# A change to a kernel

A Trainium2 kernel in raw Bass. Each change is traced through the code before it is run; then its result is given, and at the end why.

## The inputs

From the reference program:

~~~python
D_MODEL = 1024
BATCH = 1
SEQ = 512
DEPTH = 1
HEAD_DIM = 64
DIL_CONFIGS = ((128, 1), (512, 4), (2048, 16))
N_DIL_GROUPS = 3
DIL_HEADS = 4
DIL_WIDTH = DIL_HEADS * HEAD_DIM
MOBA_HEADS = 8
MOBA_WIDTH = MOBA_HEADS * HEAD_DIM
MOBA_BLOCK = 256
MOBA_TOPK = 3
MOBA_QCHUNK = 16
RMS_EPS = 1e-6
NEG_INF = -1e30
SPLIT_SIZES = (N_DIL_GROUPS * 3 * DIL_WIDTH, DIL_WIDTH, 3 * MOBA_WIDTH, MOBA_WIDTH, D_MODEL, D_MODEL)
IN_COLS = N_DIL_GROUPS * 3 * DIL_WIDTH + DIL_WIDTH + 4 * MOBA_WIDTH + 2 * D_MODEL
kernel_name = 'hybrid_dilated_moba_gated'
_drawn_inputs = setup_inputs
def setup_inputs(seed: int = 0) -> dict:
    key = jax.random.key(seed)
    ks = jax.random.split(key, 8)
    x = jax.random.normal(ks[0], (BATCH, SEQ, D_MODEL), jnp.float32)
    norm_g = 1.0 + 0.05 * jax.random.normal(ks[1], (DEPTH, D_MODEL), jnp.float32)
    w_in = jax.random.normal(ks[2], (DEPTH, D_MODEL, IN_COLS), jnp.float32) * D_MODEL ** -0.5
    b_merge = 0.1 * jax.random.normal(ks[3], (DEPTH, 2 * D_MODEL), jnp.float32)
    w_pa = jax.random.normal(ks[4], (DEPTH, DIL_WIDTH, D_MODEL), jnp.float32) * DIL_WIDTH ** -0.5
    w_pb = jax.random.normal(ks[5], (DEPTH, MOBA_WIDTH, D_MODEL), jnp.float32) * MOBA_WIDTH ** -0.5
    w_out = jax.random.normal(ks[6], (DEPTH, D_MODEL, D_MODEL), jnp.float32) * D_MODEL ** -0.5
    final_g = 1.0 + 0.05 * jax.random.normal(ks[7], (D_MODEL,), jnp.float32)
    return {'x': x, 'norm_g': norm_g, 'w_in': w_in, 'b_merge': b_merge,
            'w_pa': w_pa, 'w_pb': w_pb, 'w_out': w_out, 'final_g': final_g}
def setup_inputs(seed=0):
    import zlib
    import numpy as np
    out = dict(_drawn_inputs(seed))
    spreads = {}
    factors = {'norm_g': 3.942, 'b_merge': 8.0}
    for name, (base, spread) in spreads.items():
        noise = np.random.default_rng([zlib.crc32(name.encode()), seed]).standard_normal(out[name].shape)
        drawn = base * np.exp(spread * noise) if base else spread * noise
        out[name] = jnp.asarray(drawn.astype(out[name].dtype))
    for name, factor in factors.items():
        out[name] = (out[name] * factor).astype(out[name].dtype)
    return out
~~~

## The kernel

This version passes the check below. Parts that the changes do not touch are left out, as marked.

~~~python
from contextlib import ExitStack
import concourse.bass as bass
from concourse import mybir
import numpy as np
F32 = mybir.dt.float32
F32R = mybir.dt.float32r
I32 = mybir.dt.int32
ALU = mybir.AluOpType
ACT = mybir.ActivationFunctionType
AX = mybir.AxisListType
P = 128
SEQ = 512
D = 1024
TT = SEQ // P
KT_D = D // P
HD = 64
HU = 4
UW = HU * HD
EPS = 1e-6
BIG = 1e32
# ... lines 21 to 26 stand in the diff
DIL = [1, 4, 16]
C_A = NDIL * 3 * UW
# ... lines 29 to 37 left out
for u, kind in enumerate(UNITS):
# ... lines 39 to 50 left out
OPS = []
for kind, c in PARTS:
# ... lines 53 to 58 left out
for part in PARTS:
# ... lines 60 to 64 left out
for kind, c in LOADS[len(CHUNKS):]:
# ... lines 66 to 72 left out
for m in reversed(range(len(SPLITS))):
# ... lines 74 to 76 left out
    elif item[1] < 2:
# ... lines 78 to 80 left out
assert all(DUE[a] <= DUE[b] for a, b in zip(SPLITS, SPLITS[1:]))
def first_due(q):
# ... lines 83 to 89 stand in the diff
NWS = len(W_PLACES)
NWB = 5
# ... lines 92 to 94 left out
NRAW = 3
# ... lines 96 to 102 left out
LOAD_OF = {item: n for n, item in enumerate(LOADS)}
def step_kind(n):
    return CHUNKS[n // 2][0]
# ... lines 106 to 113 left out
def pbank(n):
    return n % 2
# ... lines 116 to 122 left out
    return sum(1 for m in range(n) if in_residues(m))
def taken_count(n):
    return sum(1 for m in range(n + 1)
               if m % 2 == n % 2 and not stacks(m) and not in_residues(m))
# ... lines 127 to 145 left out
    for i, (at, n) in enumerate(prow(kind)):
# ... lines 147 to 152 left out
    T_KEYS.append((sum(n for _, n in T_KEYS), max(SEQ - P * _kt, 256)))
# ... lines 154 to 169 left out
HEADS = []
# ... lines 171 to 173 left out
    x.n, x.unit, x.kind = h, h // HU, UNITS[h // HU]
    x.local, x.pair, x.part = h % HU, (h % HU) // 2, HD * (h % 2)
    x.fills, x.rows, x.blocks, x.minima = fills(x.kind), prow(x.kind), blocks(x.kind), minima(x.kind)
    x.s0, x.m0, x.t0 = _s, _m, _t
# ... lines 178 to 184 left out
assert TURN_BANK.index(2) % 2 == 0
# ... lines 186 to 188 left out
    return 6 * (h // HU + 1) + h % HU
# ... lines 190 to 201 stand in the diff
def gated_in(slot):
    return [n for n, g in enumerate(GATED) if g[0] == slot]
# ... lines 204 to 209 stand in the diff
        def sb(name, shape, dt, stack=top):
            return stack.enter_context(nc.sbuf_tensor(name, shape, dt))
        def sem(name):
            return top.enter_context(nc.semaphore(name))
        raw = sb("raw", [P, NRAW, KT_D * 256], F32)
        wstack = ExitStack()
# ... lines 216 to 224 left out
        o_dil = sb("o_dil", [P, NDIL, TT, UW], F32, ostack)
        with ExitStack() as stack:
            V_odd = sb("V_odd", [P, TT, UW], F32, stack)
# ... lines 228 to 240 left out
        ident = sb("ident", [P, P], F32)
# ... lines 242 to 265 left out
        astack = ExitStack()
# ... lines 267 to 269 left out
        with ExitStack() as stack:
            V_even = sb("V_even", [P, TT, UW], F32, stack)
            with ExitStack() as inner:
                fold_one = sb("fold_one", [P, 4, 256], F32, inner)
            ws_fifth = sb("ws_fifth", [P, 2, 512], F32R, stack)
        V_split_even = sb("V_split_even", [P, TT, HU, 2, HD], F32R, astack)
# ... lines 276 to 282 stand in the diff
            third_full = sb("third_full", [P, 512], F32, stack)
            third_parts = sb("third_parts", [P, 2, 512], F32R, stack)
        pT_hi = sb("pT_hi", [P, T_WIDE], F32R, astack)
        pT_lo = sb("pT_lo", [P, T_WIDE], F32R, astack)
        o_lows = sb("o_lows", [HD, SEQ], F32, astack)
        o_full = sb("o_full", [P, 4, SEQ], F32, astack)
        zf = sb("zf", [P, 6, SEQ], F32, astack)
        dil_T = sb("dil_T", [P, 2, SEQ], F32, astack)
# ... lines 291 to 293 left out
        gdif = sb("gdif", [P, NDIL * TT, NDIL, HU], F32, astack)
        gexp = sb("gexp", [P, NDIL * TT, NDIL, HU], F32, astack)
        gsum = sb("gsum", [P, NDIL * TT, NDIL, HU], F32, astack)
        gtot = sb("gtot", [P, NDIL * TT, HU], F32, astack)
        grec = sb("grec", [P, NDIL * TT, HU], F32, astack)
        coef = sb("coef", [P, NDIL * TT, HU], F32, astack)
        fmin = sb("fmin", [P, 2 * HU, TT], F32, astack)
        fsum = sb("fsum", [P, 2 * HU, TT], F32, astack)
# ... lines 302 to 308 stand in the diff
        t_two = sb("t_two", [P, 4, 2, 512], F32R)
        with ExitStack() as stack:
            gate_first = sb("gate_first", [P, 4, SEQ], F32, stack)
        merged_first = sb("merged_first", [P, 4, SEQ], F32R)
# ... lines 313 to 321 left out
        ps = top.enter_context(nc.psum_tensor("ps", [P, 8, 512], F32))
        def ybank(d):
            return TB if d == ND - 1 else SB
        SB, TB, PVB, MB = 2, 4, 6, 7
        TURN_BANKS = [TB, TB + 1, MB]
# ... lines 327 to 354 left out
        folds_out = [sem(f"folds_out{i}") for i in range(4)]
        wq_in = [sem(f"wq_in{i}") for i in range(2)]
        ws_ready = sem("ws_ready")
        ws_hi = sem("ws_hi")
# ... lines 359 to 364 stand in the diff
        third_out = [sem(f"third_out{i}") for i in range(2)]
# ... lines 366 to 391 left out
        folded_hi = sem("folded_hi")
        folded_lo = sem("folded_lo")
# ... lines 394 to 405 left out
        proj_taken = [sem(f"proj_taken{b}") for b in range(2)]
# ... lines 407 to 412 left out
        misc_taken = sem("misc_taken")
# ... lines 414 to 417 left out
        turned = sem("turned")
        turn_taken = [sem(f"turn_taken{b}") for b in range(3)]
        valued = sem("valued")
        v_split_hi = sem("v_split_hi")
        turned_hi = sem("turned_hi")
        frec_ready = sem("frec_ready")
        normed = sem("normed")
        o_lows_ready = sem("o_lows_ready")
        values_taken = sem("values_taken")
# ... lines 427 to 432 left out
        gexp_ready = sem("gexp_ready")
        coef_ready = sem("coef_ready")
        o_scaled = sem("o_scaled")
# ... lines 436 to 497 left out
        def fold_full(n):
            return fold_two[:, :, :] if n % 2 else fold_one[:, :, :]
# ... lines 500 to 551 left out
        def residue_order(kind, t):
            return t if kind in (BAND, FULL) else t.rearrange("p (i r) -> p r i", r=TT)
        def residue_major(kind, t):
            return t if kind in (BAND, FULL) else t.rearrange("p (r i) -> p r i", r=TT)
        def nmin(h, i, n=1):
            if h.unit < NDIL:
                return stats[:, i:i + n, 8 * h.unit + h.local]
            return fmin[:, h.n - NDIL * HU, i:i + n]
        def row_sum(h, i):
# ... lines 561 to 570 stand in the diff
        def halves(e):
            return slice(HD * e, HD * e + HD), slice(HD - HD * e, 2 * HD - HD * e)
        def before_in_place(n):
            last = HEADS[HU * (n // 6 - 1) + 2 * (n % 2) + 1]
            return last.s0 + len(last.fills)
        def turn_taken_wait(eng, fill):
            b = TURN_BANK[fill]
            eng.wait_ge(turn_taken[b], bank_turns(b, fill + 1))
# ... lines 579 to 589 left out
        def _(sp):
            for i in range(TT):
                sp.dma_start(xs[:, i, :], x_t[:, i, :]).then_inc(x_in[i], 16)
            def place_values(u):
                V = V_odd if u % 2 else V_even
# ... lines 595 to 604 left out
                    heads = KTs[:, 2 * j + e, :, :].bitcast(F32)
                    sp.dma_start(heads[other, :, :], heads[same, :, :]).then_inc(k_copied[j], 16)
# ... lines 607 to 613 stand in the diff
                    sp.wait_ge(folds_out[k], 16)
                else:
# ... lines 616 to 621 stand in the diff
            def load_fold(m):
                sp.dma_start(folded[:, m, :, :, :].rearrange("p e k c -> p (e k c)").bitcast(F32),
                             folds_dram[:, m, :]).then_inc(folds_in[m], 16)
            for n, (k, c) in enumerate(LOADS):
# ... lines 626 to 646 left out
                elif k == "y":
                    at = P * c
                    dst = slot[:, 0:6 * P].rearrange("p (k c) -> p k c", k=6)
                    sp.dma_start(dst[:, 0:2, :], w_pa_t[:, :, at:at + P]).then_inc(s, 16)
                    sp.dma_start(dst[:, 2:6, :], w_pb_t[:, :, at:at + P]).then_inc(s, 16)
                else:
                    dst = slot.rearrange("p (k c) -> p k c", k=KT_D)
                    if n == 0:
                        at = CHUNKS[c][1]
                        sp.dma_start(dst[:, :, 0:P], w_in_t[:, :, at:at + P]).then_inc(first_half_in[0], 16)
                        sp.dma_start(dst[:, :, P:256], w_in_t[:, :, at + P:at + 256]).then_inc(first_half_in[1], 16)
# ... lines 658 to 669 stand in the diff
                    sp.wait_ge(scored, _s)
                    for m in (1, 0, 2):
                        load_fold(m)
                if (k, c) == ("r", 0):
                    sp.wait_ge(valued, NH)
                    load_fold(3)
            sp.wait_ge(masked, _s)
            sp.dma_start(fg[:, :], final_g.partition_broadcast(P)).then_inc(fg_in, 16)
# ... lines 678 to 696 left out
        def _(pool):
# ... lines 698 to 728 left out
            link(nc.gpsimd.affine_select(out=d_quad[:], in_=d_quad[:], compare_op=ALU.is_ge, fill=BIG, base=0,
# ... lines 730 to 735 stand in the diff
            pool.wait_ge(first_half_in[0], 16)
            nc.gpsimd.tensor_copy(hi[:, low_k, :], src[:, low_k, :]).then_inc(first_hi, 1)
            pool.wait_ge(first_hi, 1)
            nc.gpsimd.tensor_tensor(lo[:, low_k, :], src[:, low_k, :], hi[:, low_k, :].bitcast(F32),
                                    ALU.subtract).then_inc(first_lo, 1)
            nc.gpsimd.tensor_copy(hi[:, high_k, :], src[:, high_k, :]).then_inc(hi_ready, 1)
            pool.wait_ge(hi_ready, 1)
            nc.gpsimd.tensor_tensor(lo[:, high_k, :], src[:, high_k, :], hi[:, high_k, :].bitcast(F32),
                                    ALU.subtract).then_inc(lo_ready, 1)
            pool.wait_ge(first_half_in[1], 16)
            src, kt = raw_half(1)
            nc.gpsimd.tensor_copy(ring(w_hi, 1, kt), src).then_inc(hi_ready, 1)
            def normalise(h):
                pool.wait_ge(frec_ready, h.n - NDIL * HU + 1)
                for i, (at, n) in enumerate(h.rows):
                    row = probs[:, h.n % 2, at:at + n]
                    nc.gpsimd.tensor_tensor(row, row, frec[:, h.n - NDIL * HU, i:i + 1].broadcast_to([P, n]),
# ... lines 753 to 758 stand in the diff
                nc.gpsimd.tensor_tensor(o, o, c.unsqueeze(2).broadcast_to([P, TT * HU, HD]),
# ... lines 760 to 766 stand in the diff
                if item[0] == "wo":
                    k = item[1]
                    nc.gpsimd.tensor_tensor(wo("lo", k), raw_out(k), wo("hi", k).bitcast(F32),
                                            ALU.subtract).then_inc(lo_ready, 1)
# ... lines 771 to 773 left out
                nc.gpsimd.tensor_tensor(slot_of(w_lo, o), op_source(item), slot_of(w_hi, o).bitcast(F32),
                                        ALU.subtract).then_inc(lo_ready, 1)
            def third_sum(k):
                pool.wait_ge(wq_in[k % 2], 16 * (k // 2 + 1))
# ... lines 778 to 784 stand in the diff
                pool.wait_ge(third_hi, k + 1)
                hi, lo = (third_place(k)[:, e, :] for e in range(2))
                nc.gpsimd.tensor_tensor(lo, third_full[:, :], hi.bitcast(F32), ALU.subtract).then_inc(third_lo, 1)
            def add_to(dst, src, done):
                nc.gpsimd.tensor_tensor(dst, dst, src, ALU.add).then_inc(done, 1)
            def weigh(i, e, done):
                cols = res(i)[:, 512 * e:512 * e + 512]
                nc.gpsimd.tensor_tensor(cols, cols, fg[:, 512 * e:512 * e + 512], ALU.mult).then_inc(done, 1)
# ... lines 793 to 836 left out
        def _(pe):
# ... lines 838 to 867 left out
            def step_pieces(n):
# ... lines 869 to 891 left out
                def value_rows(i, ks):
                    t = 2 * (n % 2) + i
                    for k in ks:
# ... lines 895 to 899 left out
                        last = pe.matmul(o, hh, wl, start=False, stop=(k == KT_D - 1))
                    if i == 1 and ks[-1] == KT_D - 1:
                        last.then_inc(projected, 1)
# ... lines 903 to 906 left out
                first = pieces[0]
# ... lines 908 to 922 stand in the diff
                if f == 0:
                    pe.wait_ge(k_copied[h.pair], 32 * (h.unit + 1))
                    pe.wait_ge(stacked, q_stacks_before(q_step) + h.local % 2 + 1)
# ... lines 926 to 928 left out
                for i, at, k0, nk in h.fills[f][2]:
                    rows = slice(P * i, P * i + P)
                    if h.kind in RESIDUE:
                        last = pe.matmul(bank[:, at:at + 2 * nk].rearrange("p (a c) -> p a c", a=2),
# ... lines 933 to 958 left out
            def values(h):
# ... lines 960 to 965 left out
                else:
                    for j in range(2):
                        proj_taken_wait(pe, unit_step(h.unit, "v", j))
                if h.kind == FULL:
                    if h.n == NDIL * HU:
                        pe.wait_ge(zeros_ready, 2)
                    for kt, (at, n) in enumerate(T_KEYS):
                        for t in (pT_hi, pT_lo):
                            last = pe.matmul(ps[:, PVB, SEQ - n:SEQ],
                                             split_values(h.unit)[:, kt, h.local, :, :].rearrange("p a c -> p (a c)"),
                                             t[:, at:at + n], start=(kt == 0 and t is pT_hi),
# ... lines 977 to 982 stand in the diff
                    for b, kt in mine:
                        last = pe.matmul(ps[:, PVB, HD * i:HD * i + HD], probsT[:, P * b:P * b + P],
                                         V[:, kt, HD * h.local:HD * h.local + HD],
                                         start=((b, kt) == mine[0]), stop=((b, kt) == mine[-1]))
                last.then_inc(valued, 1)
            for s in range(NS):
                score, turn = [], []
                if s in SCORES:
                    h = HEADS[SCORES[s]]
                    score = [lambda h=h, f=f: scores(h, f) for f in range(len(h.fills))]
                if s in TURNS:
# ... lines 994 to 1000 stand in the diff
                if score:
# ... lines 1002 to 1004 left out
                for i, piece in enumerate(pieces):
# ... lines 1006 to 1011 left out
            def product(o):
                _, q, p = OPS[o]
# ... lines 1014 to 1118 left out
        def _(act):
# ... lines 1120 to 1128 left out
            def split_high(item):
# ... lines 1130 to 1132 left out
                if item[0] == "wo":
# ... lines 1134 to 1141 left out
                    nc.scalar.copy(wo("hi", m), raw_out(m)).then_inc(hi_ready, 1)
# ... lines 1143 to 1145 left out
                o = OP_OF[item]
                slot_free_wait(act, o)
# ... lines 1148 to 1159 stand in the diff
                nc.scalar.copy(ws_place(j)[:, 0, :], ps[:, MB, :]).then_inc(ws_hi, 1)
            def ws_store(j):
                act.wait_ge(ws_lo, j + 1)
                act.dma_start(wsums_dram[:, W_KEPT[j % 3], j // 3, :, :].rearrange("p e c -> p (e c)"),
                              ws_place(j).rearrange("p e c -> p (e c)").bitcast(F32)
                              ).then_inc(ws_out[j % NWB], 16)
            def third_high(k):
                act.wait_ge(third_ready, k + 1)
                if k > 1:
# ... lines 1169 to 1174 stand in the diff
                act.dma_start(wsums_dram[:, 2, k, :, :].rearrange("p e c -> p (e c)"),
                              third_place(k).rearrange("p e c -> p (e c)").bitcast(F32)
                              ).then_inc(third_out[k % 2], 16)
# ... lines 1178 to 1219 left out
            def take_step(n):
# ... lines 1221 to 1223 left out
                if kind in ("k", "q", "v"):
# ... lines 1225 to 1227 left out
                    if kind in "kq":
                        for e in range(2):
                            same, _ = halves(e)
                            dst = KTs[same, 2 * j + e, 0, :] if kind == "k" else QTs[same, 2 * j + e, :]
                            nc.scalar.activation(residue_major(UNITS[u], dst), residue_order(UNITS[u], src[same, :]),
# ... lines 1233 to 1246 stand in the diff
                                           src).then_inc(v_rows_ready, 1)
                elif kind == "z":
                    act.wait_ge(projected, n + 1)
                    nc.scalar.activation(zf[:, n - NZ0, :], src, ACT.Tanh, scale=0.5).then_inc(z_tanh, 1)
                elif kind in ("ra", "rb"):
                    act.wait_ge(projected, n + 1)
                    b = kind == "rb"
                    act.wait_ge(turned, _t)
                    nc.scalar.activation(gate(b, 0, j), src, ACT.Tanh, scale=0.5,
                                         bias=hbias[:, 8 * b + j:8 * b + j + 1]).then_inc(proj_taken[pbank(n)], 1)
            def take_turns(h):
                for f in range(h.tfills):
                    if h.kind == FULL:
                        act.wait_ge(turned, h.t0 + f + 1)
                        act.wait_ge(valued, h.n)
# ... lines 1262 to 1264 left out
                        src, dst = ps[:, TURN_BANKS[f], 0:n], turned_columns(pT_hi, f)
# ... lines 1266 to 1271 stand in the diff
                            act.wait_ge(valued, h.n)
                        n = P * len(h.blocks[4 * f:4 * f + 4])
                        nc.scalar.copy(probsT[:, 512 * f:512 * f + n],
                                       ps[:, TB, 0:n]).then_inc(turn_taken[0], 1)
            def exps(h, between):
                for i, (at, n) in enumerate(h.rows):
# ... lines 1278 to 1282 left out
                    if i == 1:
# ... lines 1284 to 1292 stand in the diff
                act.wait_ge(exp_ready, TT * HU * (g + 1))
                cols = slice(8 * g, 8 * g + 8)
                act.dma_start(by_position(g)[:, :, cols], stats[:, :, cols]).then_inc(stats_out, 16)
            def load_stats():
                act.wait_ge(stats_out, 16 * NDIL)
                for g in range(NDIL):
                    dst = stats3[:, TT * g:TT * g + TT, :, :].rearrange("p n g c -> p n (g c)")
                    act.dma_start(dst, by_position(g)).then_inc(stats_in, 16)
# ... lines 1301 to 1315 left out
            for s in range(NS):
# ... lines 1317 to 1338 left out
                for n in gated_in(s - 2):
                    _, w, c = GATED[n]
                    if n == 0:
                        act.wait_ge(misc_ready, len(MISC))
                    if w == "a":
                        act.wait_ge(dil_gated, c + 1)
                    else:
# ... lines 1346 to 1352 stand in the diff
                    take_o_lows(HEADS[VALUES[s]])
                if s in TURNS:
                    take_turns(HEADS[TURNS[s]])
                if s == COEF - 1:
# ... lines 1357 to 1427 left out
        def _(dve):
# ... lines 1429 to 1470 left out
            def stack_parts(n):
                unit = UNITS[n // 6]
                for e in range(2):
# ... lines 1474 to 1476 left out
                    if step_kind(n) == "q":
                        hi, lo = (residue_major(unit, QTs[rows, 2 * (n % 2) + e, :]) for rows in (same, other))
                        nc.vector.scalar_tensor_tensor(out=lo, in0=src, scalar=HD ** -0.5,
                                                       in1=hi.bitcast(F32), op0=ALU.mult,
                                                       op1=ALU.subtract).then_inc(stacked, 1)
                    else:
                        hi, lo = (residue_major(unit, KTs[same, 2 * (n % 2) + e, part, :]) for part in range(2))
                        nc.vector.tensor_tensor(lo, src, hi.bitcast(F32), ALU.subtract).then_inc(k_low, 1)
            def take_step(n):
# ... lines 1486 to 1492 stand in the diff
                                            hi.bitcast(F32), ALU.subtract).then_inc(proj_taken[pbank(n)], 1)
                elif kind == "z":
                    z = zf[:, n - NZ0, :]
# ... lines 1496 to 1512 stand in the diff
            def gate_moba(c):
                dve.wait_ge(values_taken, NDIL * HU + 2 * c + 2)
                proj_taken_wait(dve, NZ0 + 2 + c)
                z = zf[:, 2 + c, :]
                nc.vector.tensor_tensor(z, o_full[:, c, :], z, ALU.mult).then_inc(moba_gated, 1)
# ... lines 1518 to 1521 left out
            def gated_lows(n):
                _, w, c = GATED[n]
                t = c if w == "a" else 2 + c
                dve.wait_ge(gated_hi, n + 1)
                nc.vector.tensor_tensor(gat_lo[:, t, :], zf[:, t, :], gat_hi[:, t, :].bitcast(F32),
                                        ALU.subtract).then_inc(gated_lo, 1)
# ... lines 1528 to 1534 stand in the diff
                            src = src.rearrange("p (a c) -> p a c", a=2)
# ... lines 1536 to 1541 stand in the diff
                            dve.wait_ge(valued, h.n)
                        n = P * len(h.blocks[4 * f:4 * f + 4])
                        nc.vector.tensor_copy(probsT[:, 512 * f:512 * f + n],
                                              ps[:, TB + 1, 0:n]).then_inc(turn_taken[1], 1)
            def mask_fill(h, f):
                lo, hi, _ = h.fills[f]
                dve.wait_ge(scored, h.s0 + f + 1)
                if h.n >= 2 and f == 0:
                    last = HEADS[h.n - 2]
                    dve.wait_ge(turned, last.t0 + last.tfills)
                at = pfill(h.kind, f)
                dst = probs[:, h.n % 2, at + lo:at + hi]
                if h.kind in RESIDUE:
                    dist = (d_quad if h.kind == QUAD else d_hex)[:, :].unsqueeze(1).broadcast_to([P, 2, P])
                    dst = dst.rearrange("p (i c) -> p i c", i=2)
# ... lines 1557 to 1574 left out
            def softmax_in(h, between):
                k = 0
                for f in range(len(h.fills)):
                    mask_fill(h, f)
                    if f == min(1, len(h.fills) - 1):
                        between()
                    while k < len(h.minima) and h.minima[k][2] < f:
                        min_rows(h, k)
                        k += 1
                while k < len(h.minima):
# ... lines 1585 to 1597 stand in the diff
                dve.wait_ge(stats_in, 16 * NDIL)
                m = [stats3[:, :, g, 0:HU] for g in range(NDIL)]
                link(nc.vector.tensor_tensor(gmin[:], m[0], m[1], ALU.min))
                link(nc.vector.tensor_tensor(gmin[:], gmin[:], m[2], ALU.min))
                nc.vector.tensor_tensor(gdif[:], gmin[:].unsqueeze(2).broadcast_to([P, NDIL * TT, NDIL, HU]),
                                        stats3[:, :, :, 0:HU], ALU.subtract).then_inc(gdif_ready, 1)
            def coef_end():
                dve.wait_ge(gexp_ready, 1)
                link(nc.vector.tensor_tensor(gsum[:], gexp[:], stats3[:, :, :, HU:2 * HU], ALU.mult))
                link(nc.vector.tensor_tensor(gtot[:], gsum[:, :, 0, :], gsum[:, :, 1, :], ALU.add))
                link(nc.vector.tensor_tensor(gtot[:], gtot[:], gsum[:, :, 2, :], ALU.add))
                link(nc.vector.reciprocal(grec[:], gtot[:]))
                for g in range(NDIL):
                    r = slice(TT * g, TT * g + TT)
                    nc.vector.tensor_tensor(coef[:, r, :], gexp[:, r, g, :], grec[:, r, :],
                                            ALU.mult).then_inc(coef_ready, 1)
            def merge(d):
                c, j = d // 2, d % 2
                ga, gb_ = (gate(b, c, j) for b in range(2))
                dve.wait_ge(consumed, OP_OF[("y", d, 1)] + 1)
                if c == 0:
# ... lines 1619 to 1629 left out
                nc.vector.tensor_tensor(merged_part("lo", d), ps[:, ybank(d), :], merged_part("hi", d).bitcast(F32),
                                        ALU.subtract).then_inc(mrg_lo_ready, 1)
# ... lines 1632 to 1677 left out
            def fold(n):
# ... lines 1679 to 1693 left out
                elif n == 2:
                    dve.wait_ge(folded_lo, 1)
                    add(hi[0], hi[2], ALU.subtract, 1)
                    add(out, lo[0], ALU.add, 2)
                    add(out, lo[2], ALU.subtract, 3)
                else:
                    dve.wait_ge(folded_lo, 2)
# ... lines 1701 to 1707 stand in the diff
                _, q, p = OPS[o]
# ... lines 1709 to 1788 left out
                nc.vector.tensor_tensor(ms_part(n, "lo", c), ms_bank(n, c), ms_part(n, "hi", c).bitcast(F32),
                                        ALU.subtract).then_inc(ms_lo, 1)
# ... lines 1791 to 1795 left out
            for s in range(NS):
# ... lines 1797 to 1800 left out
                for n in gated_in(s - 1):
                    _, w, c = GATED[n]
                    (gate_dilated if w == "a" else gate_moba)(c)
# ... lines 1804 to 1813 stand in the diff
                    coef_end()
                if s in VALUES:
                    take_values(HEADS[VALUES[s]])
                if s in SCORES and HEADS[SCORES[s]].kind == FULL:
                    recips(HEADS[SCORES[s]])
# ... lines 1819 to 1947 left out
~~~

## The check

Each version is built for the chip and then run in the instruction-level simulator with its race detector on. The run must end, and the outputs must be finite and agree with the reference within bounds. A version can fail by a data race, a semaphore race, a deadlock, NaN or inf, wrong values, a read of memory that it has not written, or a refusal by the build. The simulator fills memory that was never written with NaN and refuses most reads of bytes that still belong to an earlier tile.

## Change 1, to the kernel above

~~~diff
--- before.py
+++ after.py
@@ -21,6 +21,7 @@
 BAND, QUAD, HEX, FULL = range(4)
 UNITS = [BAND, QUAD, HEX, FULL, FULL]
 RESIDUE = (QUAD, HEX)
+SPLIT = (BAND, FULL)
 NU = len(UNITS)
 NH = NU * HU
 NDIL = 3
@@ -83,7 +84,9 @@
     return OP_OF[("r", q, 0)] - AHEAD
 FOLD_SLOTS = [2, 3, 4, 10]
 FOLD_COUNT = [0, 3, 5, 8, 10]
-FOLD_STORES = [7, 8, 9, 9]
+FOLD_STORES = [6, 7, 8, 9]
+EARLY_AT = [0, 1, 2, 2]
+COEF_LOAD = 18
 W_PLACES = [(12, 1), (13, 1), (14, 1), (15, 1), (16, 0), (16, 1), (17, 1), (18, 1), (19, 1), (20, 1), (21, 1), (22, 0)]
 W_END = (22, 1)
 W_KEPT = [0, 1, 3]
@@ -190,12 +193,10 @@
 SCORES = {scores_slot(h): h for h in range(NH)}
 TURNS = {scores_slot(h) + 1: h for h in range(NH)}
 VALUES = {scores_slot(h) + 2: h for h in range(NH)}
-MISC = []
 COEF = scores_slot(NDIL * HU - 1) + 2
 COEF_END = COEF + 5
-SCALED = [COEF + 6, COEF + 6, COEF + 7]
-NTURN = 2
-MISC += [(COEF + 7 + 2 * g + c, (c, g)) for g in range(NTURN) for c in range(2)]
+SCALED = [COEF + 8, COEF + 6, COEF + 7]
+MISC = [(COEF_END + 1, "coef")] + [(COEF + 9 + c, c) for c in range(2)]
 LAST_MISC = scores_slot(NH - 1) + 2
 GATED = [(LAST_MISC, "a", 0), (LAST_MISC, "b", 0), (LAST_MISC, "b", 1),
          (LAST_MISC + 1, "a", 1), (LAST_MISC + 1, "b", 2), (LAST_MISC + 1, "b", 3)]
@@ -204,6 +205,7 @@
 def hybrid_layer_program(nc, x, norm_g, w_in, b_merge, w_pa, w_pb, w_out, final_g, out):
     stats_dram = nc.dram_tensor("stats_by_position", (SEQ, NDIL * 8), F32, kind="Internal").ap()
     folds_dram = nc.dram_tensor("folds", (P, 4, 2048), F32, kind="Internal").ap()
+    coef_dram = nc.dram_tensor("coef_by_head", (2, 2, SEQ), F32, kind="Internal").ap()
     wsums_dram = nc.dram_tensor("output_weight_sums", (P, 4, 4, 2, 512), F32, kind="Internal").ap()
     top = ExitStack()
     with top:
@@ -276,7 +278,10 @@
         with ExitStack() as stack:
             probsT = sb("probsT", [P, 7 * P], F32, stack)
             early = ExitStack()
-            folded_early = sb("folded_early", [P, 4, 2, 4, 256], F32R, early)
+            folded_early = sb("folded_early", [P, 3, 2, 4, 256], F32R, early)
+            band_hi = sb("band_hi", [P, 8 * P], F32R, early)
+            band_lo = sb("band_lo", [P, 8 * P], F32R, early)
+            band_lows = sb("band_lows", [HD, SEQ], F32, early)
             early.close()
             wq_raw = sb("wq_raw", [P, 2, 2, D], F32, stack)
             ws_parts = sb("ws_parts", [P, 3, 2, 512], F32R, stack)
@@ -302,7 +307,9 @@
         frec = sb("frec", [P, 2 * HU, TT], F32, astack)
         with ExitStack() as stack:
             V_rows = sb("V_rows", [P, TT, UW], F32, stack)
-        third_again = sb("third_again", [P, 2, 512], F32R, astack)
+        with ExitStack() as stack:
+            third_again = sb("third_again", [P, 2, 512], F32R, stack)
+        coef_rows = sb("coef_rows", [P, 2, SEQ], F32, astack)
         astack.close()
         hstack.close()
         t_three = sb("t_three", [P, 4, 2, 512], F32R)
@@ -359,6 +366,9 @@
         ws_lo = sem("ws_lo")
         ws_out = [sem(f"ws_out{i}") for i in range(NWB)]
         zeros_ready = sem("zeros_ready")
+        band_zeros = sem("band_zeros")
+        coef_out = sem("coef_out")
+        coef_in = sem("coef_in")
         third_ready = sem("third_ready")
         third_hi = sem("third_hi")
         third_lo = sem("third_lo")
@@ -561,10 +571,18 @@
             if h.unit < NDIL:
                 return stats[:, i, 8 * h.unit + HU + h.local:8 * h.unit + HU + h.local + 1]
             return fsum[:, h.n - NDIL * HU, i:i + 1]
+        BAND_PIECES = [[(0, 512, 0)], [(0, 256, 512), (256, P, 896)]]
+        BAND_HIGHS = 3 * HU
+        def band_out(c):
+            return o_dil[:, BAND, :, :].rearrange("p t c -> p (t c)")[:, SEQ * c:SEQ * c + SEQ]
+        def coef_turned():
+            return gdif[0:TT * HU, :, :, :].rearrange("p n g h -> p (n g h)")[:, 0:P]
+        def lows_count(h):
+            return h.n + 1 if h.kind == BAND else h.n - NDIL * HU + HU + 1
         def split_values(u):
             return V_split_odd if u % 2 else V_split_even
         def v_steps_before(n):
-            return sum(1 for m in range(n) if step_kind(m) == "v" and UNITS[m // 6] == FULL)
+            return sum(1 for m in range(n) if step_kind(m) == "v" and UNITS[m // 6] in SPLIT)
         def turned_columns(t, f):
             t = t[:, T_FILL * f:T_FILL * f + T_FILL]
             return t if f < 2 else t.rearrange("p (a b c) -> p a b c", a=2, b=2)[:, :, 0, :]
@@ -607,7 +625,7 @@
             def store_fold(m):
                 sp.wait_ge(folded_lo, m + 1)
                 sp.dma_start(folds_dram[:, m, :],
-                             folded_early[:, m, :, :, :].rearrange("p e k c -> p (e k c)").bitcast(F32)
+                             folded_early[:, EARLY_AT[m], :, :, :].rearrange("p e k c -> p (e k c)").bitcast(F32)
                              ).then_inc(folds_out[m], 16)
             def load_output_weights(k):
                 if k < 2:
@@ -616,6 +634,16 @@
                     sp.wait_ge(ws_ready, 3 * (k - 1))
                     sp.wait_ge(third_ready, k - 1)
                 sp.dma_start(wq_raw[:, k % 2, :, :], w_out_t[:, :, k, :]).then_inc(wq_in[k % 2], 16)
+            def place_coef():
+                sp.wait_ge(misc_taken, 1)
+                rows = coef_dram.rearrange("c e (t s) -> (c e t) s", t=TT)
+                sp.dma_start(rows, coef_turned()).then_inc(coef_out, 16)
+                sp.wait_ge(coef_out, 16)
+                sp.wait_ge(third_out[1], 32)
+                for c in range(2):
+                    for e in range(2):
+                        sp.dma_start(coef_rows[HD * e:HD * e + HD, c, :],
+                                     coef_dram[c, e, :].partition_broadcast(HD)).then_inc(coef_in, 16)
             def load_sum(n, t):
                 sp.dma_start(t[:, :, :, :].rearrange("p k e c -> p (k e c)").bitcast(F32),
                              wsums_dram[:, n, :, :, :].rearrange("p k e c -> p (k e c)")).then_inc(t_in[n], 16)
@@ -658,12 +686,14 @@
                     else:
                         at = CHUNKS[c][1] if k == "w" else (C_RA, C_RB)[SEVEN[c][0]] + 256 * SEVEN[c][1]
                         sp.dma_start(dst, w_in_t[:, :, at:at + 256]).then_inc(s, 16)
-                if n in FOLD_STORES:
+                if n in FOLD_STORES[:3]:
                     store_fold(FOLD_STORES.index(n))
                 if n in W_LOADS:
                     load_output_weights(W_LOADS.index(n))
                 if n == FOLD_STORES[3]:
                     store_fold(3)
+                if n == COEF_LOAD:
+                    place_coef()
                 if n == len(CHUNKS) - 1:
                     for m in range(4):
                         sp.wait_ge(folds_out[m], 16)
@@ -730,6 +760,8 @@
                                          pattern=[[-1, P]], channel_multiplier=1))
             nc.gpsimd.iota(d_hex[:].bitcast(I32), [[-1, P]], base=0, channel_multiplier=1).then_inc(consts_ready, 1)
             pool.wait_ge(consts_ready, 2)
+            for t in (band_hi, band_lo):
+                nc.gpsimd.tensor_scalar(t[:, 6 * P:7 * P], ident[:], 0.0, None, ALU.mult).then_inc(band_zeros, 1)
             src, kt = raw_half(0)
             hi, lo = ring(w_hi, 0, kt), ring(w_lo, 0, kt)
             low_k, high_k = slice(0, FIRST_K), slice(FIRST_K, KT_D)
@@ -753,6 +785,13 @@
                                             ALU.mult).then_inc(normed, 1)
             def scale_group(g):
                 pool.wait_ge(values_taken, HU * (g + 1))
+                if g == BAND:
+                    pool.wait_ge(coef_in, 64)
+                    out_rows = o_dil[:, BAND, :, :].rearrange("p t c -> p (t c)")
+                    nc.gpsimd.tensor_tensor(dil_T[:, :, :].rearrange("p c s -> p (c s)"), out_rows,
+                                            coef_rows[:, :, :].rearrange("p c s -> p (c s)"),
+                                            ALU.mult).then_inc(o_scaled, 1)
+                    return
                 pool.wait_ge(coef_ready, NDIL)
                 o = o_dil[:, g, :, :].rearrange("p t (h c) -> p (t h) c", c=HD)
                 c = coef[:, TT * g:TT * g + TT, :].rearrange("p t h -> p (t h)")
@@ -760,7 +799,7 @@
                                         ALU.mult).then_inc(o_scaled, 1)
             def add_residue_groups():
                 quad, hexa = (o_dil[:, g, :, :].rearrange("p t c -> p (t c)") for g in (QUAD, HEX))
-                pool.wait_ge(o_scaled, NDIL)
+                pool.wait_ge(o_scaled, NDIL - 1)
                 nc.gpsimd.tensor_tensor(quad, quad, hexa, ALU.add).then_inc(o_scaled, 1)
             def split_low(item):
                 pool.wait_ge(hi_ready, split_count(item))
@@ -778,7 +817,7 @@
                 if k:
                     pool.wait_ge(third_lo, k)
                 else:
-                    pool.wait_ge(folds_out[3], 16)
+                    pool.wait_ge(valued, HU)
                 nc.gpsimd.tensor_tensor(third_full[:, :], wq(k, 1, 1), wq(k, 0, 1),
                                         ALU.subtract).then_inc(third_ready, 1)
             def third_low(k):
@@ -908,15 +947,21 @@
                 pieces[0] = lambda: (start(), first())
                 return pieces
             misc_begun, third_begun = [0], [0]
-            def turn_misc(m, c, g):
+            def turn_misc(m, at):
                 if m:
                     pe.wait_ge(misc_taken, m)
                 if third_begun[0]:
                     pe.wait_ge(turn_taken[2], third_begun[0])
                 misc_begun[0] += 1
-                pe.wait_ge(o_scaled, 1 if g == BAND else NDIL + 1)
-                for t in range(TT):
-                    last = pe.transpose(ps[:, MB, P * t:P * t + P], o_dil[:, g, t, P * c:P * c + P], ident[:, :])
+                if at == "coef":
+                    pe.wait_ge(coef_ready, 1)
+                    last = pe.transpose(ps[0:TT * HU, MB, 0:P], coef[:, 0:TT, :].rearrange("p t h -> p h t"),
+                                        ident[:, :])
+                else:
+                    pe.wait_ge(o_scaled, NDIL)
+                    for t in range(TT):
+                        last = pe.transpose(ps[:, MB, P * t:P * t + P], o_dil[:, QUAD, t, P * at:P * at + P],
+                                            ident[:, :])
                 last.then_inc(misc_ready, 1)
             def scores(h, f):
                 q_step = unit_step(h.unit, "q", h.pair)
@@ -977,6 +1022,18 @@
                                              stop=(kt == TT - 1 and t is pT_lo))
                     last.then_inc(valued, 1)
                     return
+                if h.kind == BAND:
+                    if h.n == 0:
+                        pe.wait_ge(band_zeros, 2)
+                    for kt in (0, 2, 1, 3):
+                        at = P * min(kt, TT - 2)
+                        for t in (band_hi, band_lo):
+                            last = pe.matmul(ps[:, PVB, at:at + 2 * P],
+                                             split_values(h.unit)[:, kt, h.local, :, :].rearrange("p a c -> p (a c)"),
+                                             t[:, 2 * P * kt:2 * P * kt + 2 * P], start=(kt in (0, 2) and t is band_hi),
+                                             stop=(kt == TT - 1 and t is band_lo))
+                    last.then_inc(valued, 1)
+                    return
                 V = V_odd if h.unit % 2 else V_even
                 for i in range(TT):
                     mine = [(b, kt) for b, (q, kt, _) in enumerate(h.blocks) if q == i]
@@ -994,7 +1051,7 @@
                     h = HEADS[TURNS[s]]
                     turn = [lambda h=h, f=f: turns(h, f) for f in range(h.tfills)]
                 between = score[:2]
-                misc = [lambda m=m, at=at: turn_misc(m, *at) for m, (slot, at) in enumerate(MISC) if slot == s]
+                misc = [lambda m=m, at=at: turn_misc(m, at) for m, (slot, at) in enumerate(MISC) if slot == s]
                 value = [lambda: values(HEADS[VALUES[s]])] if s in VALUES else []
                 between += misc + value if score else [lambda: None] * 3 * len(value) + value + misc
                 between += score[2:] + turn
@@ -1148,12 +1205,15 @@
                 nc.scalar.copy(slot_of(w_hi, o), op_source(item)).then_inc(hi_ready, 1)
             def fold_high(n):
                 act.wait_ge(folded_full, FOLD_COUNT[n + 1])
-                nc.scalar.copy(folded_early[:, n, 0, :, :], fold_full(n)).then_inc(folded_hi, 1)
+                if n == 3:
+                    act.wait_ge(folds_out[2], 16)
+                nc.scalar.copy(folded_early[:, EARLY_AT[n], 0, :, :], fold_full(n)).then_inc(folded_hi, 1)
             def ws_high(j):
                 if j == 0:
                     act.wait_ge(folded_lo, 4)
-                elif 2 <= j < NWB:
-                    act.wait_ge(folds_out[2 + (j == 4)], 16)
+                    act.wait_ge(valued, HU)
+                elif j == 2:
+                    act.wait_ge(folds_out[3], 16)
                 elif j >= NWB:
                     act.wait_ge(ws_out[j % NWB], 16 * (j // NWB))
                 act.wait_ge(ws_ready, j + 1)
@@ -1169,6 +1229,8 @@
                     act.wait_ge(third_out[k % 2], 16 * (k // 2))
                 elif k:
                     act.wait_ge(v_placed, 16 * TT * 2)
+                else:
+                    act.wait_ge(values_taken, HU)
                 nc.scalar.copy(third_place(k)[:, 0, :], third_full[:, :]).then_inc(third_hi, 1)
             def third_store(k):
                 act.wait_ge(third_lo, k + 1)
@@ -1233,14 +1295,13 @@
                                                  ACT.Copy,
                                                  scale=HD ** -0.5 if kind == "q" else 1.0).then_inc(split_hi, 1)
                     else:
-                        if UNITS[u] == FULL:
-                            act.wait_ge(valued, HU * (u - 1))
+                        if UNITS[u] in SPLIT:
+                            if u:
+                                act.wait_ge(valued, HU * (u - 1))
+                            elif j:
+                                act.wait_ge(folded_lo, 3)
                             nc.scalar.copy(split_values(u)[:, 2 * j:2 * j + 2, :, 0, :],
                                            src.rearrange("p (t h c) -> p t h c", t=2, h=HU)).then_inc(v_split_hi, 1)
-                        elif UNITS[u] == BAND:
-                            V = V_odd if u % 2 else V_even
-                            nc.scalar.copy(V[:, 2 * j:2 * j + 2, :].rearrange("p t c -> p (t c)"),
-                                           src).then_inc(proj_taken[pbank(n)], 1)
                         else:
                             act.wait_ge(v_placed, 16 * TT * (u - 1))
                             nc.scalar.copy(V_rows[:, 2 * j:2 * j + 2, :].rearrange("p t c -> p (t c)"),
@@ -1266,6 +1327,13 @@
                         if f == 2:
                             src = src.rearrange("p (a c) -> p a c", a=2)
                         nc.scalar.copy(dst, src).then_inc(turned_hi, 1)
+                    elif h.kind == BAND:
+                        act.wait_ge(turned, h.t0 + f + 1)
+                        if h.n:
+                            act.wait_ge(valued, h.n)
+                        for at, n, to in BAND_PIECES[f]:
+                            nc.scalar.copy(band_hi[:, to:to + n],
+                                           ps[:, TURN_BANKS[f], at:at + n]).then_inc(turned_hi, 1)
                     elif (h.t0 + f) % 2 == 0:
                         act.wait_ge(turned, h.t0 + f + 1)
                         if h.n:
@@ -1284,9 +1352,9 @@
                         between()
             def take_o_lows(h):
                 act.wait_ge(valued, h.n + 1)
-                if h.n > NDIL * HU:
+                if h.n:
                     act.wait_ge(values_taken, h.n)
-                nc.scalar.copy(o_lows[:, :], ps[HD:2 * HD, PVB, :]).then_inc(o_lows_ready, 1)
+                nc.scalar.copy(band_lows[:, :] if h.kind == BAND else o_lows[:, :], ps[HD:2 * HD, PVB, :]).then_inc(o_lows_ready, 1)
             def by_position(g):
                 return stats_dram.rearrange("(n p) c -> p n c" if DIL[g] == 1 else "(p n) c -> p n c", p=P)
             def store_stats(g):
@@ -1346,7 +1414,7 @@
                         act.wait_ge(moba_gated, c + 1)
                     t = c if w == "a" else 2 + c
                     nc.scalar.copy(gat_hi[:, t, :], zf[:, t, :]).then_inc(gated_hi, 1)
-                lows_due = s in VALUES and HEADS[VALUES[s]].kind == FULL
+                lows_due = s in VALUES and HEADS[VALUES[s]].kind in SPLIT
                 if s in SCORES:
                     exps(HEADS[SCORES[s]], lambda: lows_due and take_o_lows(HEADS[VALUES[s]]))
                 elif lows_due:
@@ -1486,7 +1554,7 @@
                 kind, u, j = step_kind(n), n // 6, n % 2
                 if kind in "kq":
                     stack_parts(n)
-                elif kind == "v" and UNITS[u] == FULL:
+                elif kind == "v" and UNITS[u] in SPLIT:
                     dve.wait_ge(v_split_hi, v_steps_before(n) + 1)
                     hi, lo = (split_values(u)[:, 2 * j:2 * j + 2, :, part, :] for part in range(2))
                     nc.vector.tensor_tensor(lo, ps[:, pbank(n), :].rearrange("p (t h c) -> p t h c", t=2, h=HU),
@@ -1496,17 +1564,18 @@
                     dve.wait_ge(z_tanh, n - NZ0 + 1)
                     nc.vector.scalar_tensor_tensor(out=z, in0=z, scalar=1.0, in1=ps[:, pbank(n), :],
                                                    op0=ALU.add, op1=ALU.mult).then_inc(proj_taken[pbank(n)], 1)
-            def take_misc(m, c, g):
+            def take_misc(m, at):
                 dve.wait_ge(misc_ready, m + 1)
-                src, acc = ps[:, MB, :], dil_T[:, c, :]
-                if g == 0:
-                    nc.vector.tensor_copy(acc, src).then_inc(misc_taken, 1)
+                if at == "coef":
+                    dve.wait_ge(gexp_ready, 1)
+                    nc.vector.tensor_copy(coef_turned(), ps[0:TT * HU, MB, 0:P]).then_inc(misc_taken, 1)
                 else:
-                    dve.wait_ge(misc_taken, m)
-                    acc = residue_order(g, acc)
-                    nc.vector.tensor_tensor(acc, residue_major(g, src), acc, ALU.add).then_inc(misc_taken, 1)
+                    dve.wait_ge(o_scaled, NDIL + 1)
+                    acc = residue_order(QUAD, dil_T[:, at, :])
+                    nc.vector.tensor_tensor(acc, residue_major(QUAD, ps[:, MB, :]), acc,
+                                            ALU.add).then_inc(misc_taken, 1)
             def gate_dilated(c):
-                m = [at for _, at in MISC].index((c, NTURN - 1))
+                m = [at for _, at in MISC].index(c)
                 dve.wait_ge(misc_taken, m + 1)
                 proj_taken_wait(dve, NZ0 + c)
                 nc.vector.tensor_tensor(zf[:, c, :], dil_T[:, c, :], zf[:, c, :], ALU.mult).then_inc(dil_gated, 1)
@@ -1528,7 +1597,7 @@
             def take_turns(h):
                 for f in range(h.tfills):
                     if h.kind == FULL:
-                        dve.wait_ge(turned_hi, 3 * (h.n - NDIL * HU) + f + 1)
+                        dve.wait_ge(turned_hi, BAND_HIGHS + 3 * (h.n - NDIL * HU) + f + 1)
                         n = P * len(h.blocks[4 * f:4 * f + 4])
                         src = ps[:, TURN_BANKS[f], 0:n]
                         if f == 2:
@@ -1536,6 +1605,12 @@
                         nc.vector.tensor_tensor(turned_columns(pT_lo, f), src,
                                                 turned_columns(pT_hi, f).bitcast(F32),
                                                 ALU.subtract).then_inc(turn_taken[f], 1)
+                    elif h.kind == BAND:
+                        for g, (at, n, to) in enumerate(BAND_PIECES[f]):
+                            dve.wait_ge(turned_hi, 3 * h.n + f + g + 1)
+                            low = nc.vector.tensor_tensor(band_lo[:, to:to + n], ps[:, TURN_BANKS[f], at:at + n],
+                                                          band_hi[:, to:to + n].bitcast(F32), ALU.subtract)
+                        low.then_inc(turn_taken[f], 1)
                     elif (h.t0 + f) % 2 == 1:
                         dve.wait_ge(turned, h.t0 + f + 1)
                         if h.n:
@@ -1585,13 +1660,17 @@
                     min_rows(h, k)
                     k += 1
             def take_values(h):
-                if h.unit < NDIL:
+                if h.kind == BAND:
+                    dve.wait_ge(o_lows_ready, lows_count(h))
+                    nc.vector.tensor_tensor(band_out(h.pair)[h.part:h.part + HD, :], ps[0:HD, PVB, :],
+                                            band_lows[:, :], ALU.add).then_inc(values_taken, 1)
+                elif h.unit < NDIL:
                     dve.wait_ge(valued, h.n + 1)
                     nc.vector.tensor_copy(o_dil[:, h.unit, :, HD * h.local:HD * h.local + HD],
                                           ps[:, PVB, 0:UW].rearrange("p (t c) -> p t c", t=TT)
                                           ).then_inc(values_taken, 1)
                 else:
-                    dve.wait_ge(o_lows_ready, h.n - NDIL * HU + 1)
+                    dve.wait_ge(o_lows_ready, lows_count(h))
                     dst = o_full[h.part:h.part + HD, (h.n - NDIL * HU) // 2, :]
                     nc.vector.tensor_tensor(dst, ps[0:HD, PVB, :], o_lows[:, :], ALU.add).then_inc(values_taken, 1)
             def coef_begin():
@@ -1701,7 +1780,7 @@
                     add(hi[1], out, ALU.subtract, 1)
                     add(out, lo[1], ALU.add, 2)
             def fold_low(n):
-                hi, lo = (folded_early[:, n, e, :, :] for e in range(2))
+                hi, lo = (folded_early[:, EARLY_AT[n], e, :, :] for e in range(2))
                 dve.wait_ge(folded_hi, n + 1)
                 nc.vector.tensor_tensor(lo, fold_full(n), hi.bitcast(F32), ALU.subtract).then_inc(folded_lo, 1)
             def combine(o):
@@ -1804,10 +1883,10 @@
                 misc = [(m, at) for m, (slot, at) in enumerate(MISC) if slot == s]
                 weight_sums((s, 0))
                 if s in SCORES:
-                    softmax_in(HEADS[SCORES[s]], lambda: [take_misc(m, *at) for m, at in misc])
+                    softmax_in(HEADS[SCORES[s]], lambda: [take_misc(m, at) for m, at in misc])
                 else:
                     for m, at in misc:
-                        take_misc(m, *at)
+                        take_misc(m, at)
                 if s == COEF:
                     coef_begin()
                 if s == COEF_END:
~~~

### Trace

1. The hunks in order:
- Constants: `SPLIT`; `FOLD_STORES` [6,7,8,9]; `EARLY_AT` [0,1,2,2]; `COEF_LOAD` 18; `SCALED` BAND moves to COEF+8; `MISC` becomes coef, 0, 1.
- `coef_dram` (2,2,512).
- SBUF: `folded_early` 3 entries; `band_hi`, `band_lo`, `band_lows` in `early`; `third_again` in its own stack; `coef_rows` after it.
- Semaphores `band_zeros`, `coef_out`, `coef_in`.
- SP: `store_fold` index, `place_coef`.
- Pool: zeroing of columns 6P:7P, `scale_group(BAND)`, residue wait, `third_sum` wait.
- PE: `turn_misc`, BAND branch of `values`.
- ACT: `fold_high`, `ws_high`, `third_high`, `take_step` v, `take_turns`, `take_o_lows`.
- DVE: v low parts, `take_misc`, `take_turns`, `take_values`, counts.

2. Space under `early`. Old `folded_early`: 4·2·4·256·4 = 32768 bytes per partition. New: 24576 + 4096 + 4096 + 2048 = 34816, which is 2048 more. It lies behind `probsT` (3584 first, outside `early`) and is overlaid by `wq_raw` 2·2·1024·4 = 16384, `ws_parts` 3·2·512·4 = 12288, `third_full` 2048 and `third_parts` 4096: 34816. The overlay has equal size, so the peak of this region need not grow. `coef_rows` is 4096; `third_again` was 4096 and `V_rows` 4096, all now in one place. Growth is nil.

3. Map the offsets after `probsT`. `folded_early` entry 0 is 0..8192, entry 1 8192..16384, entry 2 16384..24576, `band_hi` 24576..28672, `band_lo` 28672..32768, `band_lows` 32768..34816. `wq_raw` is 0..16384, entries 0 and 1. `ws_parts` is 16384..28672: place 0 16384..20480, place 1 20480..24576 (entry 2), place 2 24576..28672 (`band_hi`). `third_full` is 28672..30720 and `third_parts` 30720..34816, if the sizes read this way.

4. Who guards each overlay? `ws_high(0)` waits `folded_lo` 4 and `valued` HU. It writes place 0, entry 2, which is being stored by SP as fold 3. Before the change the fold 2 and fold 3 buffers met j = 2..4 with waits, and j = 0 had only `folded_lo` 4. So places for j = 0, 1 lay elsewhere: NWB is 5 places, three in `ws_parts` and two in `ws_fifth` or a related name. New wait `elif j == 2: folds_out[3]` fits j = 0, 1 in `ws_fifth` (its shape [2,512] is one place) or another omitted buffer. Old map: j=2 waits `folds_out[2]` (16384..24576 is old entry 2), j=3 likewise, j=4 at 24576 waits `folds_out[3]`. This confirms places j = 2, 3, 4 are `ws_parts` 0, 1, 2. For j = 2 the new wait covers entry 2; j = 4 overwrites `band_hi`, whose readers ended by `valued` HU at j = 0. Closed for ACT, in order with j = 2 before j = 3.

5. `third_full` over `band_lo`: PE reads end at `valued` HU, which Pool waits for in `third_sum(0)`. `wq_raw` overlays entries 0 and 1; `load_output_weights(k)` for k < 2 waits on `folds_out[k]` 16. Entry k is 8192 bytes, and `wq_raw[k%2]` is 8192. Closed. `third_parts` overlays half of `band_lo` and `band_lows`: `third_high(0)` waits `values_taken` HU, whose increments follow DVE reads of `band_lows`. Closed. Also the DVE writer `third_low` comes on Pool after `third_hi`.

6. Fold 3 shares entry 2 with fold 2. ACT waits `folds_out[2]` 16 before overwriting. SP stores fold 2 at load n = 8. Does SP reach n = 8 before fold 3 is needed? `store_fold(2)` waits `folded_lo` 3 only, and load 9 follows. Loads 7 and 8 wait for raw slots (NRAW 3), freed by splits of earlier items. Fold 3 is at slot 10 in FOLD_SLOTS terms. ACT's `fold_high(3)` blocks ACT; SP must get through load 8, whose raw slot is freed by item 5's operations. Chunk 5 is split at latest before fold 3, if fold 3 sits at slot 10. Could `store_fold(0)` at n = 6 stall? It waits `folded_lo` 1, fold 0 at slot 2. The placement lines are left out, yet the moves are one load earlier, which only makes SP wait more for folds 0..2: fold 2 is at slot 4, and load 9 comes after. Nothing printed closes a cycle.

7. What writes the bytes of the band buffers first? Is early memory used earlier by another tile? `V_split_odd`/`V_split_even` BAND use: unit 0 is even, so `V_split_even`. It follows a stack that holds `V_even`, `fold_one` and `ws_fifth`, then `V_split_even` in `astack` after that stack is closed only if the stack body ended; indentation shows `V_split_even` outside the with, so it does overlay nothing of `V_even`: `ExitStack` closing frees the bytes, so `V_split_even` starts where `V_even` starts. `V_split_even` is 4·4·2·64·4 = 8192. `V_even` is 4096, `fold_one` 4096, then freed, and `ws_fifth` 4096 at the same place as `fold_one`. So `V_split_even[t]` for t = 0, 1 covers 0..4096 (`V_even`) and t = 2, 3 covers 4096..8192 (`fold_one`).

8. In BAND's v step j = 1, ACT writes t 2:4 over `fold_one`. It waits `folded_lo` 3: fold 2 uses `fold_one` (n even), so its last read, `fold_low(2)`, is done. Fold 3 uses `fold_two`. Closed. Does ACT deadlock there? `folded_lo` 3 needs fold 2 at slot 4; v step j=1 is step 5 and `fold_high(2)` must precede on ACT. FOLD_SLOTS[2] is 4 and step 5's take is later or equal. Plausibly in order.

9. Next `V_even` for HEX (unit 2) overlays `V_split_even`'s first half, written by SP `place_values`. Its waits are left out; formerly it needed `valued` of unit 0, the same readers as now. `ws_fifth` at 4096 overlays t 2:4: `ws_high(0)` now waits `valued` HU. Closed, if j = 0 is `ws_fifth`; j = 1 comes later on ACT anyway.

10. V take counts. `v_steps_before` counts BAND: m = 4, 5, so FULL begins at 3. Semaphore `proj_taken` gets one increment per BAND v step, now from DVE; `taken_count` unaffected. `values` waits `proj_taken_wait` for unit v in its else branch; the lo write increments it and hi preceded. Does PE produce BAND v as [tokens, columns] in bank like FULL? The old copy to V with "p t c" matches `p (t h c)`.

11. Turns of BAND. Blocks: 7, `tfills` 2. The order must suit `BAND_PIECES`: columns 0..512 to 0..512; second 0..256 to 512..768, 256..384 to 896..1024; zero at 768..896. Kt 0 uses 0..256 (queries 0,1), kt 1 256..512 (1,2), kt 2 512..768 (2,3), kt 3 768..1024 at query 2,3: zero then block (3,3). This needs key-major block order: (0,0),(1,0),(1,1),(2,1),(2,2),(3,2),(3,3). Query-major band order is (0,0),(1,0),(1,1),(2,1),(2,2),(3,2),(3,3), with kt ascending per query as (q, kt): (0,0);(1,0);(1,1);(2,1);(2,2);(3,2);(3,3). Both coincide. Correct.

12. The PSUM accumulation: kt 0 start on 0..256, kt 2 start on 256..512, then kt 1 on 128..384, kt 3 on 256..512. The kt 2 start clears the bank's bits, including 0..256. By the skill's PSUM page, kt 1 without `first_mm` overwrites where the bit is clear. Kt 0's columns 128..256 have clear bits after kt 2's start; kt 1 hi on 128..256 then overwrites the kt 0 partial of query block 1. So query 1 would lose the key-block-0 contribution.

13. Is that rescued? Order per kt: (0 hi start), (0 lo), (2 hi start), (2 lo), (1 hi)... `start=(kt in (0, 2) and t is band_hi)` is true for kt 2 on the same bank PVB, same 128 output partitions. The zero region is the whole 2 KiB bank. Columns 0..256 keep data but lose bits; kt 1 hi on 128..256 replaces. Columns 256..384 have bits from kt 2, so they accumulate. Output for queries 128..255 misses keys 0..127, for every BAND head, with weights up to 128 tokens back: a large error. The output is finite.

14. Would a builder or simulator reading per-element start semantics save it? The simulator follows the written-bits of PSUM, and the passing code's FULL branch starts only once over a range of full width (kt 0, n = 512). The older per-query groups at `HD * i` closed each group before the next start, so cleared bits never mattered there. Here group 0 is reopened after the clear.

15. Remaining places briefly. Coef transpose: `coef[:, 0:TT, :]` as "p h t" gives 16 rows in order (h t); DRAM rows "(c e t)" match h = 2c+e. `coef_turned` is in `gdif`, 36·4 = 144 columns, cut to 128; ACT's exp read is closed by `gexp_ready`. `scale_group(BAND)` waits `values_taken` 4 and `coef_in` 64 = 4·16. `o_scaled`: HEX or QUAD at COEF+6, +7, then the sum, 3, then BAND, 4; `take_misc` waits 4. The residue add writes the third increment on Pool if placed before BAND; that slot line is left out. Band outputs by head are at partition halves and match `dil_T`. `lows_count`: FULL first is HU+1 = 5. `BAND_HIGHS` = 3·4 = 12. These agree.

16. Forecast: the second `start` in one bank is met on every schedule and costs a block's contribution. The race suspects close. Wrong values are expected.

Verdict before the run: it gives wrong values (chance of passing: 10 in 100).

### Result

The version was refused by the build.

~~~text
AssertionError: matmul: the stationary operand (lhsT) lowers to [[48, 128], [1, 4], [4, 4]], which must be a [K, M] pattern with exactly one free dimension (got 3 dims including the partition dim); slice or rearrange lhsT so its free dims merge (the compiler back end: "RHS AP can only have one free dimension")
  line 875, in hybrid_layer_program: @block.tensor
  line 1065, in _: other()
  line 1054, in <lambda>: misc = [lambda m=m, at=at: turn_misc(m, at) for m, (slot, at) in enumerate(MISC) if slot == s]
  line 958, in turn_misc: last = pe.transpose(ps[0:TT * HU, MB, 0:P], coef[:, 0:TT, :].rearrange("p t h -> p h t"),
~~~

## Trying a fix

The message refuses the stationary operand of the coef transpose in `turn_misc`. `coef` holds 12 x 4 = 48 elements per partition, so `[48, 128]` is the partition dim. `rearrange("p t h -> p h t")` leaves `[1, 4]` for h and `[4, 4]` for t, which cannot merge. The change's new `last = pe.transpose(...)` sets it off. A repair can give one free dim of 16. Reading (t h) does, but turned rows then come token-block first, so `place_coef` must route them. Four stores, one per t, do that without moving the coefficients. The refusal hides the fault of steps 12 and 13: kt 2's start clears kt 0's bits before kt 1 adds to columns 128 to 255. Each half of the bank must finish before the next start.

~~~diff
--- before.py
+++ after.py
@@ -637,7 +637,8 @@
             def place_coef():
                 sp.wait_ge(misc_taken, 1)
-                rows = coef_dram.rearrange("c e (t s) -> (c e t) s", t=TT)
-                sp.dma_start(rows, coef_turned()).then_inc(coef_out, 16)
-                sp.wait_ge(coef_out, 16)
+                rows = coef_dram.rearrange("c e (t s) -> t (c e) s", t=TT)
+                for t in range(TT):
+                    sp.dma_start(rows[t, :, :], coef_turned()[HU * t:HU * t + HU, :]).then_inc(coef_out, 16)
+                sp.wait_ge(coef_out, 16 * TT)
                 sp.wait_ge(third_out[1], 32)
                 for c in range(2):
@@ -956,5 +957,5 @@
                 if at == "coef":
                     pe.wait_ge(coef_ready, 1)
-                    last = pe.transpose(ps[0:TT * HU, MB, 0:P], coef[:, 0:TT, :].rearrange("p t h -> p h t"),
+                    last = pe.transpose(ps[0:TT * HU, MB, 0:P], coef[:, 0:TT, :].rearrange("p t h -> p (t h)"),
                                         ident[:, :])
                 else:
@@ -1026,11 +1027,10 @@
                     if h.n == 0:
                         pe.wait_ge(band_zeros, 2)
-                    for kt in (0, 2, 1, 3):
-                        at = P * min(kt, TT - 2)
+                    for kt, b, n, q in ((0, 0, 2, 0), (1, 2, 1, 1), (2, 4, 2, 2), (1, 3, 1, 2), (3, 6, 2, 2)):
                         for t in (band_hi, band_lo):
-                            last = pe.matmul(ps[:, PVB, at:at + 2 * P],
+                            last = pe.matmul(ps[:, PVB, P * q:P * q + P * n],
                                              split_values(h.unit)[:, kt, h.local, :, :].rearrange("p a c -> p (a c)"),
-                                             t[:, 2 * P * kt:2 * P * kt + 2 * P], start=(kt in (0, 2) and t is band_hi),
-                                             stop=(kt == TT - 1 and t is band_lo))
+                                             t[:, P * b:P * b + P * n], start=(kt in (0, 2) and t is band_hi),
+                                             stop=((kt, q) in ((1, 1), (3, 2)) and t is band_lo))
                     last.then_inc(valued, 1)
                     return
~~~

The 16 coefficients are adjacent, so the operand has one free dim. Row 4t + h goes to head h, token block t, and the wait counts 64, all four stores. Columns 0 to 255 receive kt 0 and kt 1 before kt 2 starts the other half, so no partial sum loses its bits. Risks are a refusal of the permuted DRAM view, the left-out slot of the residue sum, and an unseen circular wait at load 18. A pass is more likely than not. Chance of passing: 62 in 100.

The patched version failed with a data race.

~~~text
PsumBankConflict: PSUM bank conflict (core 0): DVE READ(ps) and the earlier Activation READ(ps) both use PSUM bank 5, partitions 0-31, and nothing orders them: the earlier instruction is Activation instruction #54 and engine DVE is only synchronized with Activation instructions through #53. Two engines may not access one 2048-byte PSUM bank within the same 32-partition quadrant at the same time, reads included and whether or not their bytes overlap (here partitions 0-127 on Activation and 0-127 on DVE): the bank is one single-ported RAM per partition and the hardware does not arbitrate. On trn2 the NEFF runs to completion and NRT reports TRAINIUM_NC_ERROR_TYPE_PSUM_COLLISION (NRT_EXEC_COMPLETED_WITH_ERR, code 1004), a colliding read can return corrupted data and a colliding Activation or DVE write is mostly dropped; measured for every pairing of a PE write, an Activation read or write and a DVE read or write in one block, clean across quadrants and across banks. Order the two with a semaphore wait, or put them on different banks. (neuron-cc's scheduler fences such pairs, in a pass co
~~~

### A second try, on top of the first

The first try's fault is gone: the refusal no longer appears, and a race that it hid shows in the change's BAND turns. The run stopped there, so the patched stores and `values` are not yet shown right. Bank 5 is `TURN_BANKS[1]`, `TB + 1`, and only fill 1 of `BAND_PIECES` has two pieces. ACT copies both to `band_hi`, one `turned_hi` each. DVE waits for `3 * h.n + f + g + 1`. At g = 0 that counts the first copy alone, #53 of the message, while #54, the second copy, may still read the bank. A repair can hold DVE's first read of a fill until ACT's last. Those counts are 1 and 3 past `3 * h.n`, which `f + len(BAND_PIECES[f])` gives. The message is cut at the end.

~~~diff
--- before.py
+++ after.py
@@ -1607,6 +1607,6 @@
                                                 ALU.subtract).then_inc(turn_taken[f], 1)
                     elif h.kind == BAND:
-                        for g, (at, n, to) in enumerate(BAND_PIECES[f]):
-                            dve.wait_ge(turned_hi, 3 * h.n + f + g + 1)
+                        dve.wait_ge(turned_hi, 3 * h.n + f + len(BAND_PIECES[f]))
+                        for at, n, to in BAND_PIECES[f]:
                             low = nc.vector.tensor_tensor(band_lo[:, to:to + n], ps[:, TURN_BANKS[f], at:at + n],
                                                           band_hi[:, to:to + n].bitcast(F32), ALU.subtract)
~~~

DVE now enters bank 5 only after both ACT copies of the fill. ACT's second copy waits for nothing from DVE beyond what its first did, so the later count adds no circle. Fill 0 keeps its count, and the third increment of each head still leads FULL to start at 12. What stays open is everything after this point: the slots of the residue sum, load 18 and the overlays, most of them in left-out lines. Chance of passing: 72 in 100.

The patched version passed the check.

The run confirms that the turned coefficients, the regrouped `values` and the `turned_hi` wait pass together; the patched version was not run on a chip. The patch cures the faults for the check. VectorE's first subtract no longer overlaps ScalarE's second copy, an overlap that the bank rule forbids in any case, and `values` issues ten matmuls, not eight. No run tested the regrouping alone. "Each half of the bank must finish before the next start": a single start at kt 0 also fits the PSUM page.

## Why change 1 failed

Two free dims of more than one element each merge only if the outer step equals the inner step times the inner count. Here the outer step is 1 and the inner product is 4·4 = 16, so they stay two. The build's message states the deciding rule: the stationary operand of a matmul has exactly one free dimension. Before the change, `turn_misc` transposed only plain slices of `o_dil`, with 128 adjacent columns each.

The race follows the bank rule on the Trainium skill's PSUM page: ScalarE and VectorE may not read one bank in the same quadrant at once, whichever columns they touch. The old BAND turns gave each fill's bank to one engine, and the FULL turns make one copy per fill before VectorE's wait passes.

The same page gives the rule for the start flag: it clears the written-bits of the whole bank on the 32-partition quadrants that the matmul writes, and a later matmul without it overwrites where a bit is clear. The older loop finished each query block before the next start.

On a chip. The build refuses this version, so no program exists and nothing reaches a chip.

The trace in hindsight. Step 15 went wrong. It took "`coef[:, 0:TT, :]` as "p h t"" and checked only that 16 rows come out in (h t) order. It assumed that a permuted view is a legal stationary operand; the steps 1 and 4 from the printed shape would have shown two unmergeable dims.

Steps 12 and 13 named a second fault, the start at kt 2 clearing the bits of the whole bank. The PSUM page supports it. The patched version closes the first half of the bank before that start, so it lacks the fault; its effect was not run.

Step 11 checked only the columns of `BAND_PIECES`. The counts of `turned_hi` also needed checking against the number of copies per bank. Step 16's "The race suspects close" therefore claimed too much, as the first try's run shows, and its forecast of wrong values missed the refusal by the build.

Step 7 contradicts itself on whether `V_split_even` overlays `V_even`; its later byte map is the one step 8 used. Step 4 likewise first says that `ws_high(0)` writes place 0 of `ws_parts`, then infers from the old waits that places j = 2, 3 and 4 are `ws_parts` 0, 1 and 2. Step 5 calls `third_low` a DVE writer, but the printed code issues it from `nc.gpsimd`, on Pool.

To carry over. When a change adds a transpose or matmul on a rearranged slice, write out the stationary operand's step and count pairs and check that its free dims merge into one, before checking the order of the output rows. When it splits one bank's copy into pieces, check that every piece is ordered, one way or the other, against each access of another engine to that bank in the same quadrants; here the first read had to wait for the last piece, because no piece waits for a read.
